# A change to a kernel

A Trainium2 kernel in Tile. Each change is traced through the code before it is run; then its result is given, and at the end why.

## The inputs

From the reference program:

~~~python
D_MODEL = 1024
BATCH = 1
SEQ = 1024
DEPTH = 2
GRID_W = 64
CTX_LEN = 256
N_FOURIER_GROUPS = 4
FOURIER_GROUP_DIM = D_MODEL // 8
FOURIER_WIDTH = N_FOURIER_GROUPS * FOURIER_GROUP_DIM
N_SGU_HEADS = 4
SGU_HEAD_DIM = D_MODEL // 8
SGU_WIDTH = N_SGU_HEADS * SGU_HEAD_DIM
CHUNK = 128
EVEN_IN_WIDTH = FOURIER_WIDTH + 2 * SGU_WIDTH
EVEN_OUT_WIDTH = FOURIER_WIDTH + SGU_WIDTH
NA_HEADS = 16
NA_HEAD_DIM = D_MODEL // NA_HEADS
WIN_H = 8
WIN_W = 16
D_FF = 2816
CONV_W = 3
N_MOD = 6
EPS = 1e-6
NEG_INF = -1e30
N_EVEN = (DEPTH + 1) // 2
N_ODD = DEPTH // 2
kernel_name = "hybrid_fourier_sgu_natten_dit"
_drawn_inputs = setup_inputs
def setup_inputs(seed: int = 0) -> dict:
    key = jax.random.key(seed)
    ks = jax.random.split(key, 24)
    nrm = jax.random.normal
    D = D_MODEL
    return {
        "x": nrm(ks[0], (BATCH, SEQ, D), jnp.float32),
        "c": nrm(ks[1], (BATCH, D), jnp.float32),
        "ctx": nrm(ks[2], (BATCH, CTX_LEN, D), jnp.float32),
        "c_ctx": nrm(ks[3], (D,), jnp.float32),
        "norm1_g": 1.0 + 0.1 * nrm(ks[4], (DEPTH, D), jnp.float32),
        "norm2_g": 1.0 + 0.1 * nrm(ks[5], (DEPTH, D), jnp.float32),
        "ada_w": 0.5 * D ** -0.5 * nrm(ks[6], (DEPTH, D, N_MOD * D), jnp.float32),
        "ada_b": 0.02 * nrm(ks[7], (DEPTH, N_MOD * D), jnp.float32),
        "even_w_in": D ** -0.5 * nrm(ks[8], (N_EVEN, D, EVEN_IN_WIDTH), jnp.float32),
        "even_w_s": CHUNK ** -0.5 * nrm(ks[9], (N_EVEN, N_SGU_HEADS, CHUNK, CHUNK), jnp.float32),
        "even_b_s": 1.0 + 0.1 * nrm(ks[10], (N_EVEN, N_SGU_HEADS, CHUNK), jnp.float32),
        "even_w_out": EVEN_OUT_WIDTH ** -0.5 * nrm(ks[11], (N_EVEN, EVEN_OUT_WIDTH, D), jnp.float32),
        "odd_w_qkv": D ** -0.5 * nrm(ks[12], (N_ODD, D, 3 * D), jnp.float32),
        "odd_q_g": 1.0 + 0.1 * nrm(ks[13], (N_ODD, NA_HEAD_DIM), jnp.float32),
        "odd_k_g": 1.0 + 0.1 * nrm(ks[14], (N_ODD, NA_HEAD_DIM), jnp.float32),
        "odd_rpb": 0.1 * nrm(ks[15], (N_ODD, NA_HEADS, 2 * WIN_H - 1, 2 * WIN_W - 1), jnp.float32),
        "odd_w_o": D ** -0.5 * nrm(ks[16], (N_ODD, D, D), jnp.float32),
        "ffn_w_up": D ** -0.5 * nrm(ks[17], (DEPTH, D, 2 * D_FF), jnp.float32),
        "ffn_conv_w": CONV_W ** -0.5 * nrm(ks[18], (DEPTH, CONV_W, D_FF), jnp.float32),
        "ffn_conv_b": 0.02 * nrm(ks[19], (DEPTH, D_FF), jnp.float32),
        "ffn_w_down": D_FF ** -0.5 * nrm(ks[20], (DEPTH, D_FF, D), jnp.float32),
    }
def setup_inputs(seed=0):
    import zlib
    import numpy as np
    out = dict(_drawn_inputs(seed))
    spreads = {}
    factors = {'ctx': 2.769,
     'even_b_s': 3.456,
     'odd_q_g': 8.0,
     'odd_k_g': 8.0,
     'odd_rpb': 29.066,
     'ffn_conv_b': 8.0}
    for name, (base, spread) in spreads.items():
        noise = np.random.default_rng([zlib.crc32(name.encode()), seed]).standard_normal(out[name].shape)
        drawn = base * np.exp(spread * noise) if base else spread * noise
        out[name] = __import__('jax').numpy.asarray(drawn.astype(out[name].dtype))
    for name, factor in factors.items():
        out[name] = (out[name] * factor).astype(out[name].dtype)
    return out
~~~

## The kernel

This version passes the check below. Parts that the changes do not touch are left out, as marked.

~~~python
import math
from contextlib import ExitStack
import concourse.bass as bass
import concourse.tile as tile
from concourse import mybir
from concourse.masks import make_identity
from concourse._compat import with_exitstack
F32 = mybir.dt.float32
F32R = mybir.dt.float32r
AF = mybir.ActivationFunctionType
ALU = mybir.AluOpType
PSUM = bass.MemoryType.PSUM
P = 128
D = 1024
KD = D // P
NL = 1024
NCX = 256
NMOD = 6
DFF = 2816
NF = DFF // P
# ... lines 21 to 25 left out
ROWS = 16
CB = 8
PASSES = ((0, 0), (0, 1), (1, 0))
def f32(ap):
    return ap.bitcast(F32)
class Half:
    def __init__(self, n, step, fresh, span, live, kept):
        self.n, self.step, self.fresh, self.span, self.live, self.kept = n, step, fresh, span, live, kept
HALVES = ((Half(256, 256, [(0, 0, 512, 0)], [(0, 0, 512, 0)], [(0, 0, 510, 0)], (508,)),
           Half(258, 258, [(0, 512, 512, 4)], [(0, 508, 516, 0)], [(0, 510, 514, 2)], (0,))),
          (Half(320, 324, [(0, 0, 512, 0), (1, 0, 128, 512)], [(0, 0, 512, 0), (1, 0, 128, 512)],
                [(0, 0, 510, 0), (1, 0, 126, 512)], (508, 636)),
           Half(324, 324, [(0, 512, 512, 4), (1, 128, 128, 520)], [(0, 508, 516, 0), (1, 124, 132, 516)],
                [(0, 510, 514, 2), (1, 126, 130, 518)], (0, 516))))
WIDTH = (4 * 258, 4 * 324)
# ... lines 41 to 47 stand in the diff
        return self.acc[:, NL:NL + NCX] if b == 2 else self.acc[:, b * 512:(b + 1) * 512]
    def add(self, k, b, x):
        self.n += 1
        self.lasts[b] = self.tmp[self.n % 2][:, :x.shape[1]]
        self.net.sq_add(k, self.cols(b), x, self.lasts[b])
    def get(self, b):
        return self.cols(b), self.lasts[b]
class Ffn:
# ... lines 56 to 70 stand in the diff
        self.w2 = net.width // 2
        self.acts, self.wds, self.raw, self.slots, self.hf = {}, {}, {}, {}, {}
# ... lines 73 to 83 stand in the diff
        lo = i // 14 * h.step
        return self.slabs[i % 14][:, lo:lo + h.n]
    def first_weights(self):
# ... lines 87 to 93 stand in the diff
        for j, a in enumerate(self.hfa):
            self.hf[j], self.hf[j + 4] = a[:, 0], a[:, 1]
        self.hf[3] = self.t([P, self.w2], "g", bufs=1)
        self.hf[7] = self.t([P, 8 * P], "wq", bufs=3)[:, :self.w2]
        for names in (("A00", "S2"), ("S1", "S4")):
            t = self.net.t(self.net.wpool, [P, 2, KD, P], "wh", F32R, bufs=2)
            for i, x in enumerate(names):
                self.slots[x] = t[:, :, 4 * i:4 * i + 4]
    def scaled(self, s, i, k, o, r):
        nc, net = self.nc, self.net
        st, lo, n, c = self.halves[s].fresh[i]
        sh, gs = net.mod[:, self.layer, st, 3, :], net.gs[:, self.layer, 1, st, :]
        nc.vector.scalar_tensor_tensor(o, self.xs[st][k][:, lo:lo + n], gs[:, k:k + 1], r, ALU.mult, ALU.mult)
        nc.scalar.activation(o, o, AF.Identity, bias=sh[:, k:k + 1])
    def first_norm(self, i):
        st, lo, n, c = self.halves[0].fresh[i]
        for k in range(KD):
# ... lines 111 to 169 stand in the diff
        op = nc.gpsimd.tensor_tensor
        raw = {}
        def load(i):
            t = net.t(net.wpool, [P, KD, P], "wr", bufs=2)
            lo = i * DFF + f * P
            nc.sync.dma_start(t, up[:, lo:lo + P].rearrange("(k p) n -> p k n", p=P))
            raw[f"A{i}0"], raw[f"A{i}1"] = t[:, 0:4], t[:, 4:8]
# ... lines 177 to 185 stand in the diff
                raw["S3"], raw["S2"] = raw["A10"], x
# ... lines 187 to 193 stand in the diff
        raw = self.t([P, 2, 512], "wrd")
        f, lo = j // 2 * 2, j % 2 * 512
# ... lines 196 to 214 stand in the diff
            self.soon = self.up_weights(1, self.slots)
            self.soon["load0"]()
# ... lines 217 to 352 stand in the diff
        self.uid = 0
    def nm(self, s):
        self.uid += 1
        return f"{s}_{self.uid}"
    def t(self, pool, shape, tag, dtype=F32, bufs=None):
        if bufs is None:
            bufs = self.psbufs.get(tag)
        kw = {} if bufs is None else {"bufs": bufs}
        return pool.tile(shape, dtype, tag=tag, name=self.nm(tag), **kw)
    def split(self, h, l, src, e=None):
        self.nc.scalar.activation(h, src, AF.Copy)
        return (e or self.nc.vector).tensor_tensor(l, src, f32(h), ALU.subtract)
    def raw_weights(self, src, tag="wr"):
        raw = self.t(self.wpool, [P, KD, P], tag, bufs=2)
        self.nc.sync.dma_start(raw, src.rearrange("(k p) n -> p k n", p=P))
        return raw
    def weights(self, src, raw=None, e=None):
        raw = self.raw_weights(src) if raw is None else raw
# ... lines 371 to 373 left out
    def proj(self, items, srcs, order=range(KD), by_block=False, hooks=None, apart=False):
        nc = self.nc
        order = list(order)
        hooks = hooks or {}
        if by_block:
            for i, s in enumerate(srcs):
                some = [(w, outs[i:i + 1]) for w, outs in items if len(outs) > i]
# ... lines 381 to 392 left out
    def mm3(self, out, l, r, first=True, last=True):
# ... lines 394 to 428 left out
        self.mod = self.t(cp, [P, 2, 2, NMOD, KD], "mod")
        self.gs = self.t(cp, [P, 2, 2, 2, KD], "gs")
        def early():
            c = k1()
            nc.scalar.activation(self.sT[:, :, 0], c[:, 0:8], AF.Silu)
            nc.scalar.activation(self.sT[:, :, 1], c[:, 8:16], AF.Silu)
            self.n1g, self.n2g, self.convb = c[:, 16:32], c[:, 32:48], c[:, 48:92]
            self.adab = k2()
# ... lines 437 to 455 left out
        acc = self.t(self.ps, [P, 512], "pq")
# ... lines 457 to 472 left out
        bias = self.adab[:, layer * 48 + j * 8:layer * 48 + j * 8 + 8].rearrange("p (q b) -> p q b", b=2)
# ... lines 474 to 487 left out
        acc = room()
# ... lines 489 to 523 left out
    def sq_add(self, k, acc, x, tmp):
        nc = self.nc
        nc.scalar.activation(acc if k == 0 else tmp, x, AF.Square)
        if 0 < k < KD - 1:
            nc.gpsimd.tensor_tensor(acc, acc, tmp, ALU.add)
    def presum(self, acc):
        pre = self.t(self.cpool, [P, 8], "pre", bufs=3)[:, :acc.shape[1] // P]
        self.nc.vector.tensor_copy(pre, self.colsum(acc))
        return pre
    def rstd_col(self, pre, last):
        nc = self.nc
        n = last.shape[1] // P
        col = self.t(self.cpool, [P, 8], "rcol", bufs=3)[:, :n]
        nc.vector.tensor_tensor(col, self.colsum(last), pre, ALU.add)
        nc.scalar.activation(col, col, AF.Sqrt, bias=self.eps)
        nc.vector.reciprocal(col, col)
        return col
    def roots(self, x):
        self.nc.scalar.activation(self.junk, x, AF.Sqrt, bias=self.eps, scale=0.0)
    def spread_to(self, out, col):
        for i in range(0, col.shape[1], 4):
            n = min(4, col.shape[1] - i)
# ... lines 546 to 552 stand in the diff
            for e, w, outs in mats:
                self.proj([(w, [outs[b]])], [srcs[b]], order, hooks=queue.pop(0) if queue else None)
                with self.tc.high_priority():
                    update(e, b, outs[b])
                    square(e, b)
            def sums(b=b):
                with self.tc.high_priority():
                    a, last = acc(b)
                    cols[b] = self.rstd_col(self.presum(a), last)
            def rest(b=b):
                with self.tc.high_priority():
# ... lines 564 to 575 stand in the diff
    def norm_block(self, xs, r, hs, layer, n, s, scratch):
        nc = self.nc
        sh = self.mod[:, layer, s, 0 if n == 0 else 3, :]
        gs = self.gs[:, layer, n, s, :]
        w = r.shape[1]
        ts = {}
        def scaled(k):
            ts[k] = scratch()[:, :w]
            nc.vector.scalar_tensor_tensor(ts[k], xs[k], gs[:, k:k + 1], r, ALU.mult, ALU.mult)
        ahead = 1
        for k in range(KD + ahead):
            if k < KD:
                scaled(k)
                nc.scalar.activation(hs[k][0], ts[k], AF.Identity, bias=sh[:, k:k + 1])
            if k >= ahead:
                j = k - ahead
                nc.vector.scalar_tensor_tensor(hs[j][1], ts[j], sh[:, j:j + 1], f32(hs[j][0]), ALU.add, ALU.subtract)
    def blocks(self, xl, xc, h):
        res = []
        for st, x, lo, n, c, ho in ((0, xl, 0, 512, 0, self.lat), (0, xl, 512, 512, 512, self.lat + 512),
                                    (1, xc, 0, NCX, NL, 0)):
            if x is not None:
                res.append((slice(c, c + n), st, [t[:, lo:lo + n] for t in x],
                            h and [[p[:, ho:ho + n] for p in hk] for hk in h]))
        return res
    def operand(self, i):
        tag, bufs = ("hs", 14) if i < 7 else ("hx", 2)
# ... lines 603 to 607 left out
    def srcs(self, h, ctx):
        cols = [slice(self.lat + lo, self.lat + lo + 512) for lo in (0, 512)] + [slice(0, NCX)] * ctx
        return [lambda k, p, c=c: h[k][p][:, c] for c in cols]
    def even(self, h, ada, spill, ws, hooks, close):
# ... lines 612 to 615 left out
        def go(*cols, ws=None, hooks=None, fill=0):
            hooks = hooks or {}
# ... lines 618 to 634 left out
        first = go(8, 9, ws=ws, hooks=hooks)
        with self.tc.issue_after(self.loaded.ins):
            raw = self.raw_weights(w_in[:, 10 * P:11 * P])
        ws = [self.weights(None, raw)]
# ... lines 639 to 718 left out
        ws = [self.weights(w_in[:, g * P:(g + 1) * P]) for g in range(2)]
# ... lines 720 to 783 left out
        for (f, L, ps, tb, ar, ac, mid, _), es, e in zip(streams, eo, em):
# ... lines 785 to 800 left out
        for (f, L, ps, tb, ar, ac, _, end), st, ms in zip(streams, sts, mss):
# ... lines 802 to 825 left out
        sp = self.t(pool, [P, 2, n], f"hsp{n}", F32R, bufs=1)
# ... lines 827 to 839 left out
    def cols(self, ap):
        return ap.rearrange("p (r cb c) -> p cb r c", cb=CB, c=8)
# ... lines 842 to 894 left out
        todo = []
# ... lines 896 to 945 left out
        self.bias = {}
# ... lines 947 to 959 left out
        raw = self.t(self.att0, [P, ROWS, 3, 8], "braw")
# ... lines 961 to 974 left out
        for lo, n, k0, m in ((896, 2, 1, mr), (0, 3, 0, mi), (640, 2, 0, mr)):
# ... lines 976 to 978 left out
    def attention(self, pool, first, xl):
        nc = self.nc
        self.att1 = pool
        tiles, st, ph, sums = {0: first}, {}, {}, {}
        oo, of, todo, wide, scaled, done, first_scores = [], [], [], [], [], [], []
# ... lines 984 to 1037 left out
        def high(hd, cb):
            tl, v = st[hd, cb]
            nc.scalar.activation(v[:, 0], tl, AF.Copy)
        def low(hd, cb):
            tl, v = st.pop((hd, cb))
            nc.vector.tensor_tensor(v[:, 1], tl, f32(v[:, 0]), ALU.subtract)
# ... lines 1044 to 1099 left out
        def scale(steady=False):
# ... lines 1101 to 1109 left out
        def split(steady=False):
            pr, j = done.pop()
            o, h, l = (chunk(t[:, 0:NL], j) for t in (of[pr], oo[pr][0], oo[pr][1]))
            if steady:
                nc.gpsimd.tensor_copy(h, o)
            else:
                nc.scalar.activation(h, o, AF.Copy)
            nc.gpsimd.tensor_tensor(l, o, f32(h), ALU.subtract)
        order = (('S0', 0), ('w1', 3), ('H0', 1), ('L1', 4), ('R0', 0), ('F0', 2), ('T1', 1), ('E0', 1), ('F1', 2), ('A1', 4), ('T0', 0), ('c0', 2), ('S1', 0), ('X1', 2), ('V1', 3), ('M0', 0), ('w0', 2), ('c1', 2), ('E1', 1), ('Y1', 2))
# ... lines 1119 to 1122 left out
        engines = mybir.EngineType
        proj = []
        sums[0] = self.t(pool, [P, CB, 2], "sums", bufs=2)
# ... lines 1126 to 1133 left out
        with self.tc.manual_schedule(engines={engines.PE, engines.DVE, engines.Activation}):
            for i in range(n + max(lag for _, lag in order)):
# ... lines 1136 to 1153 left out
                if i == n - 12:
                    raw = self.raw_weights(self.a["odd_w_o"][0][:, 0:P], "wh")
# ... lines 1156 to 1163 left out
            while done or todo or wide:
                if done:
                    split()
                    continue
                if not wide:
                    widen()
                spread(self.t(self.ps, [P, NL], "st"))
                scale()
                split()
            project(KD - 1)
            nc.vector.scalar_tensor_tensor(xl[0], proj[1], self.mod[:, 1, 0, 2, 0:1], xl[0], ALU.mult, ALU.add)
        return oo
    def run(self, out):
        nc, tc, a = self.nc, self.tc, self.a
        dr = tc.dram_tile
        xd = dr([KD, P, NL + NCX], F32, name="xd")
# ... lines 1180 to 1186 stand in the diff
        self.psbufs = {"ps": 2, "pq": 4}
        self.cpool = self.ctx.enter_context(pool(name="cpool", bufs=1))
        self.wpool = self.ctx.enter_context(pool(name="wpool", bufs=2))
        with tc.using_default_side("right"):
            self.xpool = self.ctx.enter_context(pool(name="xpool", bufs=8))
# ... lines 1192 to 1195 left out
        self.hpool = cstack.enter_context(pool(name="hpool0", bufs=1))
        self.width, self.lat = WIDTH[1], NCX
# ... lines 1198 to 1202 left out
        with pool(name="psa", bufs=2, space=PSUM) as self.ps:
            xl, xc = [self.xl() for _ in range(KD)], [self.xc() for _ in range(KD)]
            sstack = ExitStack()
            sp = sstack.enter_context(pool(name="start", bufs=1))
            early, late = self.setup(mp)
# ... lines 1208 to 1214 left out
            acc = self.t(sp, [P, T], "acc")
            h = [self.operand(i) for i in range(KD)]
            blks = self.blocks(xl, xc, h)
            def turn(i, k):
                n = len(xn[i])
                pt = self.t(self.ps, [P, 512], "pq")
                for j in range(n):
                    nc.tensor.transpose(pt[:, j * P:(j + 1) * P], xn[i][j][:, k * P:(k + 1) * P], self.ident)
                if i == 0:
                    nc.vector.tensor_copy(blks[i][2][k], pt[:, :n * P])
                else:
                    nc.scalar.activation(blks[i][2][k], pt[:, :n * P], AF.Copy)
# ... lines 1227 to 1238 left out
            def room():
                return self.t(mp, [P, 512], "adaw", bufs=6)
# ... lines 1241 to 1297 left out
            xl, xc, items = [], [], []
            fstack = ExitStack()
            hooks = {1: lambda: next(work), 4: lambda: (next(work), operand(3, f[3]))}
            for d in range(KD):
                x1, x2 = self.xl(), self.xc()
# ... lines 1303 to 1313 left out
                def update(e, i, out):
                    c, st, xs, _ = blks[i]
                    nc.vector.scalar_tensor_tensor(xs[e], out, self.mod[:, 0, st, 2, e:e + 1], xs[e],
                                                   ALU.mult, ALU.add)
                if d == KD - 1:
# ... lines 1319 to 1323 left out
                    hooks = self.finish(items, self.srcs(y, True), order, update, ffn, sq.get,
                                        lambda e, i: sq.add(e, i, blks[i][2][e]))
                    break
                self.proj([it[1:] for it in items], self.srcs(y, True), order=order, hooks=hooks)
                if d == 0:
                    fp = fstack.enter_context(pool(name="ffn0", bufs=1))
                    more = rest(chunks[6:], lambda: self.t(fp, [P, D], "wd", bufs=4))
                    hooks = {i: lambda: next(more, None) for i in range(KD)}
                    ffn = Ffn(self, 0, (xl, xc), [t for k in order[:7] for t in y[k]], fp)
                    sq = ffn.sq
                for e, w, outs in items:
                    for i in range(3):
                        update(e, i, outs[i])
                        sq.add(e, i, blks[i][2][e])
                items = []
        self.psbufs = {"pq": 8}
        with pool(name="psb", bufs=2, space=PSUM) as self.ps:
            h = [[ffn.slabs[2 * k + q] for q in range(2)] for k in range(KD - 1)]
            wide, cols = [], []
# ... lines 1343 to 1351 stand in the diff
                cols.append(self.rstd_col(self.presum(acc), tmp))
            def early():
                h.append(self.operand(KD - 1))
                r = self.t(fp, [P, 4, P], "ws", bufs=1).rearrange("p k n -> p (k n)")
                self.spread_to(r, cols[0])
                yield
                with tc.issue_after(ffn.tail.ins):
# ... lines 1359 to 1365 stand in the diff
                o, c = room(d, b), 0
                for x, t0, n in late[0][b]:
                    nc.scalar.activation(o[:, c:c + n], x[d][:, t0:t0 + n], AF.Square)
                    c += n
                if 0 < d < KD - 1:
                    nc.gpsimd.tensor_tensor(room(0, b), room(0, b), o, ALU.add)
            def room(d, b):
                n = 384 + 128 * b
                if d == 0 or (d == KD - 1 and b == 0):
                    lo = 384 * b if d == 0 else 896
                    return wide[0][:, lo:lo + n]
                return wide[1][:, d % 2 * 648:d % 2 * 648 + n]
            def sums(b):
                cols.append(self.rstd_col(self.presum(room(0, b)), room(KD - 1, b)))
            def norm(b):
                self.spread_to(room(0, b), cols[b + 1])
                for x, st, t0, n, c in late[1][b]:
# ... lines 1383 to 1396 left out
            first = []
# ... lines 1398 to 1404 left out
        self.hpool = self.ctx.enter_context(pool(name="hpool1", bufs=1))
        self.width, self.lat = WIDTH[0], 0
# ... lines 1407 to 1410 left out
        with pool(name="psd", bufs=2, space=PSUM, reuse_waits="tile") as self.ps, pool(name="ffn1", bufs=1) as fp:
            ffn = Ffn(self, 1, (xl,), [t for k in range(KD - 1) for t in o[k]], fp)
            sq = ffn.sq
            blks = self.blocks(xl, None, None)
            def update(e, i, out):
                xs = blks[i][2]
                nc.vector.scalar_tensor_tensor(xs[e], out, self.mod[:, 1, 0, 2, e:e + 1], xs[e], ALU.mult, ALU.add)
# ... lines 1418 to 1453 left out
            def early():
                for d in range(KD):
                    emit(d, 0, 384)
                    yield
            def done(d, b):
                if d > 0:
                    emit(d - 1, *((384, 256), (640, 384))[b])
                if d == KD - 1:
                    emit(d, *((384, 256), (640, 384))[b])
# ... lines 1463 to 1511 left out
    outs = []
# ... lines 1513 to 1519 left out
~~~

## The check

Each version is built for the chip and then run in the instruction-level simulator with its race detector on. The run must end, and the outputs must be finite and agree with the reference within bounds. A version can fail by a data race, a semaphore race, a deadlock, NaN or inf, wrong values, a read of memory that it has not written, or a refusal by the build. The simulator fills memory that was never written with NaN and refuses most reads of bytes that still belong to an earlier tile. Tile gives a tile its slot at its first write; tiles of one tag take their slots in the order in which the code first writes them, while other ready work may be reordered; a deadlock over slots is found when the kernel is built. The race detector takes semaphore waits and drains, with what follows from them, as order. Queue order serves between TensorE's matmuls and transposes, except in the row-tile case below; on another engine it does not order a compute instruction's write after an earlier compute instruction's read, whatever the distance. It also counts as data races, when nothing orders them, two engines on one PSUM bank and 32-partition quadrant, reads included; two matmuls from different row tiles of one tiling mode into one bank and quadrant; and two Pool instructions in which different Q7 cores both read or both write the same 16 partitions, the cores being counted from each operand's start partition. A wait on an engine's compute instruction covers its earlier compute instructions. Most reads of SBUF or PSUM bytes last written under another tensor's name are refused, padding included.

## Change 1, to the kernel above

~~~diff
--- before.py
+++ after.py
@@ -41,7 +41,7 @@
 class Squares:
     def __init__(self, net, pool):
         self.net, self.lasts, self.n = net, {}, 0
-        self.acc = f32(net.t(pool, [P, 2, net.width // 2], "act", F32R, bufs=4)).rearrange("p a b -> p (a b)")
+        self.acc = net.t(pool, [P, net.width], "sq", bufs=1)
         t = net.t(pool, [P, D], "wrd")
         self.tmp = t[:, 0:512], t[:, 512:1024]
     def cols(self, b):
@@ -56,15 +56,19 @@
     OPS = ("B00", "B10", "B11", "T1", "T2", "T3", "N4")
     PROD = dict(P1=("A00", "B00"), P2=("A01", "B10"), P3=("S4", "B11"), P4=("A11", "N4"), P5=("S1", "T1"),
                 P6=("S2", "T2"), P7=("S3", "T3"))
-    ORDER = ("P1", "P2", "P6", "P5", "P7", "P4", "P3")
-    FEED = dict(P2=("A00",), P6=("A01",), P5=("S2",), P7=("S1", "load0"), P4=("S3", "A11", "load1"), P3=("S4", "s"))
-    AFTER = dict(P5=1, P4=1, P3=2)
-    AFTER2 = dict(P4=1, P3=3)
-    ORDER0 = ("P1", "P2", "P3", "P5", "P6", "P7", "P4")
-    FEED0 = dict(P1=("A00",), P2=("A01",), P5=("S1",), P6=("S2", "load0"), P7=("S3",), P4=("A11", "load1", "S4", "s"))
-    FEED1 = dict(P6=("A00", "A01"), P5=("S2",), P7=("S1", "load0"), P4=("S3", "A11", "load1"), P3=("S4", "s"))
-    BESIDE = {1: (1, 3, 6), 2: (1, 2, 4, 5, 6), 3: (1, 2, 4, 5, 6)}
-    POOL = ("A00", "A01", "A11")
+    STEADY = ("P1", "X2-", "P2", "c00", "silu-", "mul-", "hA00", "P6", "acth-", "c00+", "actl-", "P5", "U", "hA01",
+              "lA00", "X3-", "P7", "hS1", "lS1", "D0", "V", "c11+", "lA01", "P4", "hS2", "hS3", "X0", "lS2", "D1", "c10",
+              "lS3", "load0", "hA11", "P3", "lA11", "load1", "X1", "N", "prep", "D2", "hS4", "c01+", "gate", "lS4", "taps", "D3", "s")
+    START = ("P1", "first", "hA00", "lA00", "oT1", "P2", "c00", "hA01", "lA01", "c00+", "P3", "oT2", "sums", "P1+", "oT3",
+             "hS1", "lS1", "c00++", "P2+", "c00p+", "P5", "oN4", "hS2", "lS2", "prep", "P6", "U", "load0", "c01+", "P7", "V",
+             "c11+", "hS3", "lS3", "c01p5", "P4", "c10", "hA11", "lA11", "gate", "load1", "hS4", "taps", "lS4", "s")
+    SECOND = ("P6", "silu-", "hA00", "U", "mul-", "P5", "acth-", "hA01", "lA00", "actl-", "P7", "hS1", "lS1", "V", "c11+",
+              "lA01", "prep", "P4", "hS2", "hS3", "lS2", "c10", "lS3", "load0", "hA11", "P3", "lA11", "load1", "hS4",
+              "c01+", "gate", "lS4", "taps", "s")
+    FREED = dict(P1="B00", P2="B10", P6="T2", P5="T1", P7="T3", P4="N4", P3="B11")
+    TURN = ("O0", "oB10", "silu-", "mul-", "w0", "O1", "acth-", "actl-", "w1", "oT2", "M04", "M05", "M14", "Y4", "M06",
+            "M15", "Y5", "oT1", "M07", "M16", "Y6", "M17", "D0", "Y7", "oT3", "X0", "D1", "D2", "X1", "oN4", "D3")
+    KEPT = ("B00", "B10", "B11", "T3", "T1", "N4", "T2")
     def __init__(self, net, layer, xs, slabs, pool):
         self.net, self.nc, self.layer, self.xs, self.slabs, self.pool = net, net.nc, layer, xs, slabs, pool
         self.halves = HALVES[len(xs) - 1]
@@ -73,11 +77,12 @@
         self.halo = net.t(pool, [P, KD, 2, 4], "halo")
         self.nd = net.nd[len(xs) - 1]
         self.hfa = [f32(self.act()) for _ in range(3)]
+        self.rx = self.t([P, P], "rx", bufs=1) if len(xs) > 1 else None
         self.sq = Squares(net, pool)
     def t(self, shape, tag, dtype=F32, bufs=None):
         return self.net.t(self.pool, shape, tag, dtype, bufs)
     def act(self):
-        return self.t([P, 2, self.w2], "act", F32R, 4)
+        return self.t([P, 2, self.w2], "act", F32R, 3)
     def part(self, s, op, k, q):
         i = (self.OPS.index(op) * 4 + k) * 2 + q
         h = self.halves[s]
@@ -87,7 +92,7 @@
         first = {x: self.t([P, 2, 4, P], "wd", F32R, 4) for x in ("A00", "S1", "S4", "S2")}
         for x in ("A01", "S3"):
             first[x] = self.slots[x] = self.t([P, 2, 4, P], "wq", F32R, 3)
-        self.first, self.busy = (self.up_weights(0, first), first), False
+        self.first = self.up_weights(0, first), first
         for x in ("load0", "load1", "s", "A00", "S2", "S1", "S4", "A01", "S3"):
             self.first[0][x]()
     def begin(self):
@@ -111,59 +116,79 @@
             self.scaled(0, i, k, self.hf[k][:, c:c + n], self.sq.cols(2 * i)[:, 0:n])
     def ahead(self):
         nc, net = self.nc, self.net
-        free = self.sq.cols(0)
-        for i, (a, b) in enumerate(zip(self.halves[0].kept, self.halves[1].kept)):
-            nc.sync.dma_start(self.nd[:, :, b:b + 4].rearrange("k p n -> p k n"), self.halo[:, :, i])
-        for i, (st, lo, n, c) in enumerate(self.halves[1].fresh):
-            r = self.sq.cols(i + 1)
-            if i == 0:
-                net.spread_to(r, self.cols[1])
-            else:
-                r = r[:, n:2 * n]
-            for k in range(KD):
-                m = k % (512 // n) * n
-                self.scaled(1, i, k, free[:, m:m + n], r)
-                nc.sync.dma_start(self.nd[k, :, c:c + n], free[:, m:m + n])
-                if i == 0 or k % 2:
-                    yield
-    def operands(self, s):
-        nc, net = self.nc, self.net
-        h = self.halves[s]
+        h = self.halves[1]
+        acc = self.sq.acc
+        m = h.n // 2 if len(self.xs) > 1 else h.n
+        if len(self.xs) > 1:
+            tmp, r = acc[:, 0:4 * m], [acc[:, 4 * m:4 * m + 512], self.rx]
+            net.spread_to(self.rx, self.cols[2][:, 1:2])
+        else:
+            tmp, r = self.t([P, 4 * m], "next", bufs=1), [acc[:, 512:1024]]
+        net.spread_to(r[0], self.cols[1])
+        b01, b00, b10, b11 = tmp = [tmp[:, i * m:(i + 1) * m] for i in range(4)]
+        yield
+        for j in range(4):
+            for q in range(h.n // m):
+                for k, x in ((j, (b00, b01)), (j + 4, (b10, b11))):
+                    for i in range(2):
+                        lo = i * h.n + q * m
+                        for c, t in zip(h.kept, range(2)):
+                            a, b = max(lo, c), min(lo + m, c + 4)
+                            if a < b:
+                                nc.scalar.activation(x[i][:, a - lo:b - lo], self.halo[:, k, t, a - c:b - c], AF.Copy)
+                        for t, (st, t0, n, c) in enumerate(h.fresh):
+                            a, b = max(lo, c), min(lo + m, c + n)
+                            if a < b:
+                                o = x[i][:, a - lo:b - lo]
+                                sh, gs = net.mod[:, self.layer, st, 3, :], net.gs[:, self.layer, 1, st, :]
+                                nc.vector.scalar_tensor_tensor(o, self.xs[st][k][:, t0 + a - c:t0 + b - c], gs[:, k:k + 1],
+                                                               r[t][:, a - c:b - c], ALU.mult, ALU.mult)
+                                nc.scalar.activation(o, o, AF.Identity, bias=sh[:, k:k + 1])
+                to = self.nd[:, j, :, q * m:(q + 1) * m]
+                for i, x in enumerate((b00, b10, b11)):
+                    nc.sync.dma_start(to[i], x)
+                yield
+                for o, x, y in ((b00, b01, b00), (b01, b11, b01), (b11, b11, b00), (b10, b10, b11)):
+                    nc.vector.tensor_tensor(o, x, y, ALU.subtract)
+                for i, x in enumerate(tmp):
+                    nc.sync.dma_start(to[3 + i], x)
+                yield
+    def bring(self, op):
+        for j in range(4):
+            x = self.part(1, op, j, 1)
+            self.nc.sync.dma_start(f32(x), self.nd[self.KEPT.index(op), j, :, :self.halves[1].n])
+    def parted(self, op):
+        for j in range(4):
+            hi, lo = self.part(1, op, j, 0), self.part(1, op, j, 1)
+            self.net.split(hi, lo, f32(lo))
+    def operands(self):
+        nc = self.nc
+        h = self.halves[0]
         n = h.n
-        later = []
+        self.late = {}
+        x = {j: (self.hf[j][:, :n], self.hf[j][:, n:2 * n], self.hf[j + 4][:, :n], self.hf[j + 4][:, n:2 * n]) for j in range(4)}
         def split(op, j, x):
-            net.split(self.part(s, op, j, 0), self.part(s, op, j, 1), x, nc.gpsimd if s == 1 and op in ("N4", "T3", "T2") else None)
-        def sub(o, x, y):
-            nc.gpsimd.tensor_tensor(o, x, y, ALU.subtract)
+            self.net.split(self.part(0, op, j, 0), self.part(0, op, j, 1), x)
         for j in range(4):
-            if s == 1:
-                a = net.t(net.hpool, [P, net.width], "hx", bufs=2)
-                self.hf[j], self.hf[j + 4] = a[:, :self.w2], a[:, self.w2:]
-                nc.sync.dma_start(a.rearrange("p (q n) -> p q n", q=2),
-                                  self.nd.rearrange("(q j) p n -> j p q n", j=4)[j])
-            else:
-                for k in (j, j + 4):
-                    for i, c in enumerate(h.kept):
-                        nc.gpsimd.tensor_copy(self.halo[:, k, i], self.hf[k][:, c:c + 4])
-            x0, x1 = self.hf[j], self.hf[j + 4]
-            b00, b01, b10, b11 = x0[:, :n], x0[:, n:2 * n], x1[:, :n], x1[:, n:2 * n]
-            split("B00", j, b00)
-            split("B10", j, b10)
-            split("B11", j, b11)
-            sub(b00, b01, b00)
-            sub(b01, b11, b01)
-            sub(b11, b11, b00)
-            sub(b10, b10, b11)
-            late = (("T1", b00), ("T2", b11), ("T3", b01), ("N4", b10))
-            if s == 0:
-                later += [(op, j, x) for op, x in late if op != "T1" or j > 1]
-                late = late[:j < 2]
-            for op, x in late:
-                split(op, j, x)
-            yield
-        for op, j, x in sorted(later, key=lambda i: self.OPS.index(i[0])):
-            split(op, j, x)
-        yield
+            for i, c in enumerate(h.kept):
+                if j < 3:
+                    nc.scalar.activation(self.halo[:, j::4, i], self.hfa[j][:, :, c:c + 4], AF.Copy)
+                else:
+                    for k in (j, j + 4):
+                        nc.scalar.activation(self.halo[:, k, i], self.hf[k][:, c:c + 4], AF.Copy)
+            split("B00", j, x[j][0])
+        for op, i in (("B10", 2), ("B11", 3)):
+            for j in range(4):
+                split(op, j, x[j][i])
+        for j in range(4):
+            b00, b01, b10, b11 = x[j]
+            for o, a, b in ((b00, b01, b00), (b01, b11, b01), (b11, b11, b00), (b10, b10, b11)):
+                nc.vector.tensor_tensor(o, a, b, ALU.subtract)
+            for op, o in (("T1", b00), ("T2", b11), ("T3", b01), ("N4", b10)):
+                if op == "T1" and j < 2:
+                    split(op, j, o)
+                else:
+                    self.late.setdefault(op, []).append(lambda op=op, j=j, o=o: split(op, j, o))
     def up_weights(self, f, slots):
         nc, net = self.nc, self.net
         up = net.a["ffn_w_up"][self.layer]
@@ -177,9 +202,11 @@
         def rows():
             raw["S1"] = self.t([P, 4, P], "ws", bufs=1)
             op(raw["S1"], raw["A10"], raw["A11"], ALU.add)
-        def split(name):
+        def high(name):
+            nc.scalar.activation(slots[name][:, 0], raw[name], AF.Copy)
+        def low(name):
             x = raw[name]
-            net.split(slots[name][:, 0], slots[name][:, 1], x, nc.gpsimd if self.busy and name in self.POOL else None)
+            nc.vector.tensor_tensor(slots[name][:, 1], x, f32(slots[name][:, 0]), ALU.subtract)
             if name == "A00":
                 op(raw["A10"], x, raw["A10"], ALU.subtract)
                 op(x, raw["S1"], x, ALU.subtract)
@@ -187,7 +214,9 @@
             if name == "S1":
                 op(x, raw["A01"], raw["S2"], ALU.subtract)
                 raw["S4"] = x
-        steps = {x: lambda x=x: split(x) for x in ("A00", "S2", "S1", "S4", "A01", "S3", "A11")}
+        steps = {}
+        for x in ("A00", "S2", "S1", "S4", "A01", "S3", "A11"):
+            steps.update({"h" + x: lambda x=x: high(x), "l" + x: lambda x=x: low(x), x: lambda x=x: (high(x), low(x))})
         steps.update(load0=lambda: load(0), load1=lambda: load(1), s=rows)
         return steps
     def fetch(self, j):
@@ -196,19 +225,23 @@
         self.nc.sync.dma_start(raw, self.net.a["ffn_w_down"][self.layer][f * P:(f + 2) * P, lo:lo + 512]
                                .rearrange("(t p) n -> p t n", p=P))
         self.raw[j] = raw
-    def down_weights(self, j):
-        raw = self.raw.pop(j)
-        self.wds[j] = []
-        for i in range(2):
+    def down_weights(self, j, some=(0, 1)):
+        raw = self.raw[j]
+        self.wds.setdefault(j, [])
+        for i in some:
             wd = self.t([P, 2, 4, P], "wd", F32R, 4)
             self.net.split(wd[:, 0], wd[:, 1], raw[:, i].rearrange("p (d n) -> p d n", n=P))
             self.wds[j].append(wd)
-    def up(self, s, f, hooks, downs, prep, beside):
+    def prep(self, j):
+        if j > 0:
+            self.down_weights(j - 1)
+        if j < NF:
+            self.fetch(j)
+    def up(self, s, f, norm):
         nc, net = self.nc, self.net
         h = self.halves[s]
         n = h.n
         g0 = s * NF + f
-        self.busy = len(downs) > 0
         if g0 == 0:
             now, w = self.first
             self.slots["A11"] = self.t([P, 2, 4, P], "wq", F32R, 3)
@@ -217,136 +250,178 @@
         else:
             w = self.slots
         soon = self.soon if g0 + 1 < 2 * NF else {}
-        steps = dict(soon) if g0 + 1 < 2 * NF else {}
+        ops = dict(soon)
         for x in ("load0", "load1", "s"):
-            steps.pop(x, None)
+            ops.pop(x, None)
         if g0 + 2 < 2 * NF:
             self.soon = self.up_weights((f + 2) % NF, self.slots)
-            steps.update((x, self.soon[x]) for x in ("load0", "load1", "s"))
-        gv = net.t(net.hpool, [P, net.width], "hx", bufs=2)
-        C0, C1 = gv[:, :2 * n], gv[:, self.w2:self.w2 + 2 * n]
-        c00, c01, c10, c11 = C0[:, :n], C0[:, n:], C1[:, :n], C1[:, n:]
+            ops.update((x, self.soon[x]) for x in ("load0", "load1", "s"))
         cw, layer = net.convw[self.layer], self.layer
-        g = self.t([P, self.w2], "g", bufs=1)[:, :2 * n]
+        x = {}
+        def room():
+            gv = net.t(net.hpool, [P, net.width], "hx", bufs=2)
+            C0, C1 = gv[:, :2 * n], gv[:, self.w2:self.w2 + 2 * n]
+            x.update(C0=C0, C1=C1, c00=C0[:, :n], c01=C0[:, n:], c10=C1[:, :n], c11=C1[:, n:])
         def product(p):
+            if p == "P1":
+                room()
             wn, bn = self.PROD[p]
-            o = net.t(net.ps, [P, 512], "pq" if p in ("P2", "P5") else "pq")[:, :n]
+            onto = self.ONTO.get(p) if g0 or p != "P3" else None
+            o = net.t(net.ps, [P, 512], "pq")[:, :n] if onto is None else x[onto]
             for k in range(4):
                 for i, (wp, sp) in enumerate(PASSES):
-                    nc.tensor.matmul(o, w[wn][:, wp, k], self.part(s, bn, k, sp), start=(k == 0 and i == 0),
-                                     stop=(k == 3 and i == 2))
-            return o
-        def add(o, x, y):
-            nc.vector.tensor_tensor(o, x, y, ALU.add)
+                    nc.tensor.matmul(o, w[wn][:, wp, k], self.part(s, bn, k, sp),
+                                     start=(onto is None and k == 0 and i == 0), stop=(k == 3 and i == 2),
+                                     skip_group_check=onto is not None)
+            x[p] = o
+        def first():
+            w["A11"] = self.t([P, 2, 4, P], "wd", F32R, 4)
+            for st in (now["A11"], soon["load1"], soon["s"]):
+                st()
+        def add(o, a, b):
+            return lambda: nc.vector.tensor_tensor(x[o], x[a], x[b], ALU.add)
+        def copy(o, a):
+            return lambda: nc.scalar.activation(x[o], x[a], AF.Copy)
         def gate():
-            w0, w1, w2 = (cw[:, j * NF + f:j * NF + f + 1] for j in range(3))
-            nc.scalar.activation(g, C0, AF.Identity, bias=net.convb[:, layer * NF + f:layer * NF + f + 1], scale=w1)
+            x["g"] = self.t([P, self.w2], "g", bufs=1)[:, :2 * n]
+            nc.scalar.activation(x["g"], x["C0"], AF.Identity, bias=net.convb[:, layer * NF + f:layer * NF + f + 1],
+                                 scale=cw[:, NF + f:NF + f + 1])
+        def taps():
+            g, C0 = x["g"], x["C0"]
+            w0, _, w2 = (cw[:, j * NF + f:j * NF + f + 1] for j in range(3))
             for _, _, m, c in h.span:
                 nc.vector.scalar_tensor_tensor(g[:, c + 1:c + m], C0[:, c:c + m - 1], w0, g[:, c + 1:c + m],
                                                ALU.mult, ALU.add)
                 nc.vector.scalar_tensor_tensor(g[:, c:c + m - 1], C0[:, c + 1:c + m], w2, g[:, c:c + m - 1],
                                                ALU.mult, ALU.add)
-            nc.scalar.activation(g, g, AF.Silu)
-        x = {}
-        todo = [("P1", lambda: nc.scalar.activation(c00, x["P1"], AF.Copy)),
-                ("P1 P6", lambda: add(c10, x["P6"], c00)),
-                ("P6 P2", lambda: add(c00, c00, x["P2"])),
-                ("P6 P5", lambda: add(c01, x["P5"], c10)),
-                ("P6 P5 P7", lambda: add(c10, c10, x["P7"])),
-                ("P6 P5 P7", lambda: add(c11, c10, x["P5"])),
-                ("P6 P5 P7 P4", lambda: add(c10, c10, x["P4"])),
-                ("P6 P5 P3", lambda: add(c01, c01, x["P3"])),
-                ("P6 P5 P3 P2", gate)]
-        order, feed = (self.ORDER if f else self.ORDER0, self.FEED if f >= 2 - s else (self.FEED0, self.FEED1)[f])
-        cut = 3 - f if f < 2 and s == 0 else 7
-        for i, p in enumerate(order):
-            if i == cut:
-                yield
-            x[p] = product(p)
-            if g0 == i == 0:
-                w["A11"] = self.t([P, 2, 4, P], "wd", F32R, 4)
-                for st in (now["A11"], soon["load1"], soon["s"]):
-                    st()
-            if i in hooks:
-                hooks[i]()
-            if i == 2:
-                prep()
-            if i in beside:
-                beside[i]()
-            for it in [it for it in todo if set(it[0].split()) <= set(x)]:
-                todo.remove(it)
-                with net.tc.high_priority():
-                    it[1]()
-            m = (self.AFTER if f != 2 else self.AFTER2).get(p, 0)
-            for fn in downs[:m]:
-                fn()
-            downs = downs[m:]
-            for st in feed.get(p, ()):
-                if st in steps:
-                    steps[st]()
-        act = self.acts[f] = self.act()
-        with net.tc.high_priority():
-            nc.vector.tensor_tensor(g, g, C1, ALU.mult)
-            self.tail = net.split(act[:, 0, :2 * h.n], act[:, 1, :2 * h.n], g)
+        def high():
+            self.acts[f] = self.act()
+            nc.scalar.activation(self.acts[f][:, 0, :2 * h.n], x["g"], AF.Copy)
+        def low():
+            a = self.acts[f]
+            self.tail = nc.vector.tensor_tensor(a[:, 1, :2 * h.n], x["g"], f32(a[:, 0, :2 * h.n]), ALU.subtract)
+        def down(d):
+            x["X%d" % d] = self.down(s, f - 2, f % 2 * 4 + d, None, True)
+        ops.update({p: lambda p=p: product(p) for p in self.PROD})
+        ops.update({"c00": copy("c00", "P1"), "c00+": add("c00", "c00", "P2"), "U": copy("c01", "P6"),
+                    "V": copy("c10", "P7"), "c11+": add("c11", "c10", "P5"), "c10": copy("c10", "P4"),
+                    "c01+": add("c01", "c01", "P3"), "c01p5": add("c01", "c01", "P5"), "gate": gate, "taps": taps,
+                    "silu": lambda: nc.scalar.activation(x["g"], x["g"], AF.Silu),
+                    "mul": lambda: nc.vector.tensor_tensor(x["g"], x["g"], x["C1"], ALU.mult), "acth": high, "actl": low,
+                    "prep": lambda: self.prep(f), "first": first, "N": lambda: next(norm, None)})
+        if 2 <= f < NF - 1:
+            for d in range(4):
+                ops["D%d" % d] = lambda d=d: down(d)
+                ops["X%d" % d] = lambda d=d: x["X%d" % d]()
+        return ops
+    ONTO = dict(P6="P1", P7="P6", P4="P7", P3="P5")
     def blocks(self, s):
         n = self.halves[s].n
         return [(0, 2 * n)] if 2 * n <= 512 else [(0, n), (n, n)]
-    def down(self, s, j, d, blocks=None):
+    def take(self, s, d, out):
         nc, net = self.nc, self.net
-        fs = j // 2 * 2, j // 2 * 2 + 1
-        h = self.halves[s]
-        for lo, m in blocks or self.blocks(s):
-            pd = net.t(net.ps, [P, 512], "pq")[:, :m]
-            for i, f in enumerate(fs):
-                for pi, (wp, sp) in enumerate(PASSES):
-                    nc.tensor.matmul(pd, self.wds[j][i][:, wp, d % 4], self.acts[f][:, sp, lo:lo + m],
-                                     start=(i == 0 and pi == 0), stop=(i == len(fs) - 1 and pi == 2))
-            for st, t0, num, c in h.live:
+        for lo, m, pd in out:
+            for st, t0, num, c in self.halves[s].live:
                 a, b = max(lo, c), min(lo + m, c + num)
                 if a < b:
                     x = self.xs[st][d][:, t0 + a - c:t0 + b - c]
                     nc.vector.scalar_tensor_tensor(x, pd[:, a - lo:b - lo], net.mod[:, self.layer, st, 5, d:d + 1], x,
                                                    ALU.mult, ALU.add)
+    def down_part(self, j, i, d, out, first, last):
+        f = j // 2 * 2 + i
+        for lo, m, pd in out:
+            for pi, (wp, sp) in enumerate(PASSES):
+                self.nc.tensor.matmul(pd, self.wds[j][i][:, wp, d % 4], self.acts[f][:, sp, lo:lo + m],
+                                      start=(first and pi == 0), stop=(last and pi == 2))
+    def outs(self, s, blocks=None):
+        return [(lo, m, self.net.t(self.net.ps, [P, 512], "pq")[:, :m]) for lo, m in blocks or self.blocks(s)]
+    def down(self, s, j, d, blocks=None, later=False):
+        out = []
+        for blk in blocks or self.blocks(s):
+            o = self.outs(s, [blk])
+            for i in range(2):
+                self.down_part(j, i, d, o, i == 0, i == 1)
+            out += o
+        if later:
+            return lambda: self.take(s, d, out)
+        self.take(s, d, out)
+    def turn(self):
+        open_, ops = {}, {}
+        def begin(i):
+            for d in range(4, KD):
+                if i == 0:
+                    open_[d] = self.outs(0)
+                self.down_part(NF - 3, i, d, open_[d], i == 0, False)
+        def last(d):
+            ops["X%d" % d] = self.down(0, NF - 2, d, None, True)
+        for i in range(2):
+            ops["O%d" % i] = lambda i=i: begin(i)
+            ops["w%d" % i] = lambda i=i: self.down_weights(NF - 1, (i,))
+            for d in range(4, KD):
+                ops["M%d%d" % (i, d)] = lambda i=i, d=d: self.down_part(NF - 1, i, d, open_[d], False, i == 1)
+        for d in range(4, KD):
+            ops["Y%d" % d] = lambda d=d: self.take(0, d, open_[d])
+        for d in range(4):
+            ops["D%d" % d] = lambda d=d: last(d)
+        ops.update(("o" + op, lambda op=op: self.parted(op)) for op in self.OPS)
+        return ops
     def run(self, hooks, beside, early, done):
-        def prep(j):
-            if j > 0:
-                with self.net.tc.high_priority():
-                    self.down_weights(j - 1)
-            if j < NF:
-                self.fetch(j)
-        for s, norm in ((0, self.ahead()), (1, beside)):
-            if s == 1:
-                next(beside, None)
-            ups = []
-            for f in range(NF):
-                ups.append(self.up(s, f, hooks, [lambda d=d, j=f - 2: self.down(s, j, j % 2 * 4 + d) for d in range(4)]
-                                   if 2 <= f < NF - 1 else [], lambda f=f: prep(f),
-                                   {i: lambda: next(norm, None) for i in self.BESIDE.get(f, ())}))
-                hooks = {}
-                if f < 2 and s == 0:
-                    next(ups[f])
-                if f or s:
-                    for one in ups:
-                        for _ in one:
-                            pass
-                    ups = []
-            side = self.operands(1) if s == 0 else early()
-            for d in range(4, KD):
-                self.down(s, NF - 3, d)
-                next(side, None)
-            prep(NF)
-            for b, block in enumerate(self.blocks(s) if s else [None]):
-                for d in range(KD):
-                    self.down(s, NF - 2 + d // 4, d, block and [block])
-                    if s:
-                        if d == 0:
-                            for _ in side:
-                                pass
-                        done(d, b)
-                    elif d % 3 == 0:
-                        next(side, None)
-            for _ in side:
-                pass
+        engines = mybir.EngineType
+        old = {}
+        def emit(toks, ops):
+            for x in toks:
+                if x[-1] == "-":
+                    if x[:-1] in old:
+                        old[x[:-1]]()
+                elif x in ops:
+                    ops[x]()
+        with self.net.tc.manual_schedule(engines={engines.PE, engines.DVE, engines.Activation, engines.Pool}):
+            for s, norm in ((0, self.ahead()), (1, beside)):
+                for f in range(NF):
+                    none = iter(())
+                    if s == 0 and f == 0:
+                        ops, nxt = self.up(0, 0, none), None
+                        for k, fns in self.late.items():
+                            ops["o" + k] = lambda fns=fns: [fn() for fn in fns]
+                        ops["sums"] = hooks[1]
+                        for x in self.START:
+                            if x in ("P1+", "c00++", "P2+", "c00p+"):
+                                nxt = nxt or self.up(0, 1, none)
+                                nxt[{"P1+": "P1", "c00++": "c00", "P2+": "P2", "c00p+": "c00+"}[x]]()
+                            else:
+                                ops[x]()
+                        old = ops
+                        continue
+                    ops = nxt if s == 0 and f == 1 else self.up(s, f, norm if s or f > 2 else none)
+                    toks = self.SECOND if s == 0 and f == 1 else self.STEADY
+                    if s == 0 and f == NF - 1:
+                        ops = dict(ops)
+                        for p, op in self.FREED.items():
+                            ops[p] = lambda fn=ops[p], op=op: (fn(), self.bring(op))
+                        ops["D0"] = lambda: self.parted("B00")
+                    if s == 1 and f == 0:
+                        ops["X0"] = lambda: self.parted("B11")
+                    emit(toks, ops)
+                    old = ops
+                if s == 0:
+                    ops = self.turn()
+                    emit(self.TURN, ops)
+                    old = ops
+        with self.net.tc.high_priority():
+            for x in ("silu", "mul", "acth", "actl"):
+                old[x]()
+        side = early()
+        for d in range(4, KD):
+            self.down(1, NF - 3, d)
+            next(side, None)
+        self.prep(NF)
+        for b, block in enumerate(self.blocks(1)):
+            for d in range(KD):
+                self.down(1, NF - 2 + d // 4, d, [block])
+                if d == 0:
+                    for _ in side:
+                        pass
+                done(d, b)
 class Net:
     def __init__(self, ctx, tc, a):
         self.ctx, self.tc, self.nc, self.a = ctx, tc, tc.nc, a
@@ -546,7 +621,7 @@
             pm = self.spread(col[:, i:i + n], n)
             self.nc.scalar.activation(out[:, i * P:i * P + pm.shape[1]], pm, AF.Copy)
     def finish(self, mats, srcs, order, update, ffn, acc, square):
-        queue, cols, left = [], {}, []
+        queue, cols = [], {}
         self.roots(acc(0)[0][:, 0:1])
         seq = (0, 2, 1) if len(srcs) == 3 else (0, 1)
         for b in seq:
@@ -564,12 +639,8 @@
                     self.spread_to(acc(b)[0], cols[b])
                 ffn.first_norm(b // 2)
                 if b == seq[-2]:
-                    left.append(ffn.operands(0))
-                    for _ in range(4):
-                        next(left[0])
+                    ffn.operands()
             if b == seq[-1]:
-                for _ in left[0]:
-                    pass
                 ffn.cols = cols
                 return {1: sums}
             queue = [{2: sums, 5: rest}] if b == seq[-2] else [{5: sums}, {5: rest}]
@@ -1180,7 +1251,7 @@
         self.kd = dr([NPAIR, 2, P, NL + NCX], F32, name="kd")
         self.vd = dr([HEADS, P, 20 * HD], F32, name="vd")
         self.qd = dr([NPAIR, 2, P, NL], F32, name="qd")
-        self.nd = [dr([KD, P, w // 2], F32, name=f"nd{i}") for i, w in enumerate(WIDTH)]
+        self.nd = [dr([7, 4, P, w // 4], F32, name=f"nd{i}") for i, w in enumerate(WIDTH)]
         self.bd = dr([HEADS, ROWS, 8, 384], F32, name="bd")
         T = NL + NCX
         pool = tc.tile_pool
@@ -1343,9 +1414,10 @@
             def scratch():
                 return self.t(fp, [P, 8 * P], "wq", bufs=3)
             def beside():
-                e = f32(ffn.act()).rearrange("p a b -> p (a b)")
+                e = ffn.t([P, self.width], "sq", bufs=1)
                 acc, tmp = e[:, 0:512], e[:, 512:1024]
-                yield
+                for _ in range(2):
+                    yield
                 for k in range(KD):
                     self.sq_add(k, acc, xl[k][:, 0:512], tmp)
                     yield
@@ -1359,7 +1431,7 @@
                     self.norm_block([x[:, 0:508] for x in xl], r[:, 0:508],
                                     [[p[:, NCX:NCX + 508] for p in hk] for hk in h], 1, 0, 0, scratch)
                 yield
-                wide.extend(f32(ffn.act()).rearrange("p a b -> p (a b)") for _ in range(2))
+                wide.extend((ffn.t([P, self.width], "sq", bufs=1), f32(ffn.act()).rearrange("p a b -> p (a b)")))
             late = ([((xl, 448, 384),), ((xl, 768, 256), (xc, 0, NCX))],
                     [((xl, 0, 508, 324, 60),), ((xl, 0, 832, 192, 64), (xc, 1, 0, NCX, 256))])
             def done(d, b):
~~~

### Trace

1. Hunks, in order.
- `Squares.acc`: own F32 tag "sq", bufs=1, instead of an "act" slot.
- Token lists `STEADY`, `START`, `SECOND`, `TURN`, `FREED`, `KEPT` replace the order tables.
- New tile `rx`; "act" bufs 4 to 3; `busy` dropped.
- `ahead`: builds seven operands in `tmp`, stores them to `nd`; new tag "next". `bring` loads them into the F32R low parts, `parted` splits in place.
- `operands`: half 0 only; halo copies on ScalarE, subtracts on VectorE, late splits kept in `self.late`.
- `up_weights`, `down_weights`: splits cut into high and low steps (`up_weights`) and by tile (`down_weights`).
- `up`: returns ops; `ONTO` chains matmuls with `start=False` onto an earlier "pq" tile.
- `down`, `take`, `turn`: deferred evacuation, more "pq" tiles open.
- `run`: one `manual_schedule` over PE, DVE, ACT, Pool.
- `finish`: calls `operands()` once. `nd` becomes [7, 4, P, w//4].
- `beside`, `wide`: use tag "sq"; one more yield.

2. Algebra of the chains. S1=A10+A11, S3=A00-A10, S2=S1-A00, S4=A01-S2. Old: c00=P1+P2, c01=P1+P6+P5+P3, c10=P1+P6+P7+P4, c11=P1+P6+P7+P5. In `STEADY`: bank X takes P1, "c00" copies it, "c00+" adds P2. P6 goes onto X, "U" gives c01=P1+P6. P7 goes onto X, "V" gives c10=P1+P6+P7, "c11+" adds bank Y=P5 before P3 lands there. P4 goes onto X, "c10" copies. P3 goes onto Y, "c01+" gives P1+P6+P5+P3. All four agree. In `START`, `onto` is None for P3 (`g0` is 0), and "c01+" plus "c01p5" supply both terms.

3. Written-bits. Could another `start=True` clear X's bits? The Trainium skill, PSUM — Partial Sum Buffer, says the first-matmul flag clears only the output's bank, that ScalarE and VectorE accesses leave the bits alone, and that a synchronised read in mid-group is allowed. Each "pq" tile is [P, 512] fp32, a whole bank, and P1 set the bits on the same `[:, :n]` columns. The reads and the following accumulations touch one tile, so Tile orders them. `skip_group_check` is set exactly for these matmuls.

4. PSUM slots, layer 0, "pq": 8, n=320, two blocks per `down`. One iteration allocates P1, P2, P5 and 8 down banks. Live at "P1": D2 and D3 of the previous trip (4) plus P1 =5. "X2-" frees 2; P2 is freed by "c00+"; P5 makes 4; "X3-" leaves X, Y; D0 makes 4; "X0" precedes D1; "c10" frees X; "X1" precedes D2; D2, D3 with Y freed by "c01+" end at 4 or 5. Each releasing read is emitted before the write that needs the slot. In `TURN`: O0 opens 4 x 2 = 8 banks. At f=21 there are no D ops, "X2-" and "X3-" drained f=20, "c10" and "c01+" drained X and Y, so all 8 are free. D0 follows Y4, Y5, Y6 (6 free); D0, D1, D2 with X0 between fit; D3 follows X1. D2 and D3 are drained by "X2-", "X3-" of s=1, f=0, since `old` holds X2 and X3. The `psbufs` of layer 1 is left out; with n=256 or 258 the peak is no higher.

5. "act", bufs=3. `hfa` takes all three. acts[0] is first written at "acth-" in `SECOND`, acts[1] at f=2, acts[2] at f=3. All late splits reading `hfa` ("oT1" to "oN4") sit in `START`, earlier. acts[3] at f=4 needs acts[0]'s slot; last readers are D0..D3 of f=3 (j=1, acts 0 and 1), emitted before. acts[21] in `TURN` needs acts[18], read last at f=19 and f=19's pair j=17 uses 16, 17; correction: j=18 at f=20 and j=19 in O0/O1 read acts 18, 19. So at "acth-" in `TURN`, acts 18, 19, 20 hold the slots. "O0" reads acts[18] last and precedes "acth-". The slot is free in time. acts[0] of s=1 comes at f=1, after `TURN` read 20 and 21.

6. "wd", bufs=4. "prep" at f writes wds[f-1] (2 tiles) and needs wds[f-3]'s slots, last read by D3 of f-1, earlier. In `TURN`, "w0" needs wds[19][0], read by "O0" before; "w1" needs wds[19][1], read by "O1" before. `fetch(21)` ran at f=21, so `raw[21]` exists. At s=1, f=0, `prep(0)` only fetches. At the start `first` holds four "wd" tiles and `first()` wants a fifth for A11, after P1 released A00; the same release existed under `g0 == i == 0`, and P1 precedes it in token order. `prep(1)` in `SECOND` follows all f=0 products.

7. "g", bufs=1, and "hx", bufs=2. "gate" of f follows "actl-" of f-1. At f=0 it follows "oN4", the last reader of `hf[3]`. `room()` of f needs gv of f-2, read last by "mul-" in f-1. `hf[7]` on "wq" is freed at "oN4"; the "wq" tiles A01, S3 and `hf[7]` fill three slots, and `slots["A11"]` is first written at "hA11" near the end of `START`, after P2 and P7 released theirs.

8. Weight slots overwritten for f+1: "hA00" after P1, "hA01" after P2, "hS1" after P5, "hS2" after P6, "hS3" after P7, "hA11" after P4, "hS4" after P3. S2, S3 are formed in "lA00" before "hS2"; S4 in "lS1". "load0" of f+2 on "wr" follows "lA01" and "lA00"... raw S2 aliases the A00 raw tile, read by "lS2" before "load0". S3 aliases A10 raw; "load1" follows "lS3", "lA11". "s" needs "ws", freed by "lS4". Each order holds.

9. `ahead` trips. Layer 0: m=162, tmp is acc[0:648], r[0] acc[648:1160], within 1296. Yields: 1 + 4x2x2 = 17; "N" runs at f=3..21, 19 calls. Layer 1: 1 + 8 = 9. Coverage, n=324: kept 0..3 and 516..519, fresh 4..515 and 520..647, all 648 columns. Layer 1: 0..3 and 4..515 of 516. `cols[2][:, 1:2]` is the second 128 context tokens; `cols[seq[-1]]` is set by "sums" in `START`. r overwrites acc after `first_norm` read it. `tmp` is the list [b01, b00, b10, b11]; after the subtracts b01=T3, b00=T1, b10=N4, b11=T2, matching `KEPT[3:]`. In layer 1 h.n=258 fills w//4=258.

10. `bring` and `parted`. Each op is brought after the last f=21 product that reads it; "B00" is parted at the "D0" token, after P1; B10, T2, T1, T3, N4 in `TURN`; B11 at "X0" of s=1, f=0, before P3. Half-1 parts use step 324 or 258; for layer 1 half 0 uses step 256 and half 1 258. With i//14 in 0..3, a part for i//14=0 then spans 0..257 and overlaps the old neighbour at 256..257, slab i%14, index i+14. Bringing B00 low (i=1,3,5,7) overwrites 2 columns of i=15 (B10, k=3), 17, 19, 21 (B11 low, half 0). P2 and P3 of f=21 read these later than "P1" and its `bring("B00")`. Tile orders these conflicting accesses in program order, so P2 and P3 read half-1 B00 data in the first two columns of those low parts. `parted("B00")` writes the high parts i=0,2,4,6 over i=14 (B10, P2 done) and 16, 18, 20 (B11 high), before P3. So P3 of f=21 in layer 1 has tokens 0, 1 of its block wrong for k=0..2 at full magnitude, and for k=3 through `bring("B10")`. Layer 0: step 324 in both halves, no overlap. Later `bring`s write each part whole, so half 1 is intact.

11. The overlap is ordered, finite and under the slab's own name: no race, no NaN. It corrupts c01 and c00 (and T1, T3, N4 inputs likewise) for a few tokens at one of 22 chunks, an order-one error there in a kernel built for near-fp32 accuracy.

12. Space: layer 0 trades one act slot (5184 B) for "sq" (5184 B) plus `rx` 512 B; layer 1 adds "next" 4128 B. The total cannot be formed. `beside` needs 2+8 calls plus one; 22 are available. `bring` writes F32R slabs through an F32 view that `parted` overwrites before any half-1 matmul reads that part.

13. Weighing. No slot cycle appears in the traced tokens. A refusal for space or for the DMA view is possible but unshown. The stride mismatch in layer 1 is certain on every schedule, so wrong values are expected.

Verdict before the run: it gives wrong values (chance of passing: 14 in 100).

### Result

The version deadlocked.

~~~text
DeadlockException: Deadlock detected!
Tile wrd_675_4818 (needed by I-4819, InstDMACopy from kernel.py::225) is waiting for a slot of tag 'wrd' of pool 'ffn0' (bufs=1); all of that tag's slots are held by wrd_653_4604.
Tile wr_691_4996 (needed by I-4997, InstDMACopy from kernel.py::200) is waiting for a slot of tag 'wr' of pool 'wpool' (bufs=2); all of that tag's slots are held by wr_669_4782, wr_670_4798.
Tile wd_673_4812 (needed by I-4813, InstActivation from kernel.py::438) is waiting for a slot of tag 'wd' of pool 'ffn0' (bufs=4); all of that tag's slots are held by wd_633_4392, wd_634_4395, wd_651_4598, wd_652_4601.
Tile ws_681_4857 (needed by I-4858, InstTensorTensor from kernel.py::204) is waiting for a slot of tag 'ws' of pool 'ffn0' (bufs=1); all of that tag's slots are held by ws_659_4643.
If the tiles on a line above must be live at the same time, raise bufs= for their tag or give some of them another tag.
  line 1588, in kernel: with _tile.TileContext(nc, schedule_with_timeline_sim=True) as tc:
~~~

## Trying a fix

In pool ffn0, wd_673_4812 is the first tile of `down_weights(2)` at f=3 of half 0. wd_633, wd_634 are `wds[0]`; wd_651, wd_652 are `wds[1]`. D3 of f=2 should release `wds[0]`, but `self.wds.setdefault(j, [])` replaced `self.wds[j] = []`. Half 1 therefore appends its tiles as entries 2 and 3, while `down_part` reads `self.wds[j][i]` with i 0 or 1: the half-0 tiles. They stay live across halves, so four slots cannot suffice; wrd_675, ws_681 and wr_691 queue behind that split. The list must restart with entry 0, still allowing `w0` then `w1`; more bufs would keep half 1 on the half-0 tiles. Separately, step 10's layer-1 overlap needs one step for both halves: 258, filling `WIDTH[0]`.

~~~diff
--- before.py
+++ after.py
@@ -32,5 +32,5 @@
     def __init__(self, n, step, fresh, span, live, kept):
         self.n, self.step, self.fresh, self.span, self.live, self.kept = n, step, fresh, span, live, kept
-HALVES = ((Half(256, 256, [(0, 0, 512, 0)], [(0, 0, 512, 0)], [(0, 0, 510, 0)], (508,)),
+HALVES = ((Half(256, 258, [(0, 0, 512, 0)], [(0, 0, 512, 0)], [(0, 0, 510, 0)], (508,)),
            Half(258, 258, [(0, 512, 512, 4)], [(0, 508, 516, 0)], [(0, 510, 514, 2)], (0,))),
           (Half(320, 324, [(0, 0, 512, 0), (1, 0, 128, 512)], [(0, 0, 512, 0), (1, 0, 128, 512)],
@@ -228,5 +228,6 @@
     def down_weights(self, j, some=(0, 1)):
         raw = self.raw[j]
-        self.wds.setdefault(j, [])
+        if 0 in some:
+            self.wds[j] = []
         for i in some:
             wd = self.t([P, 2, 4, P], "wd", F32R, 4)
~~~

Each half now reads its own two tiles, so D3 of f=2 is the last use of wd_633 and wd_634. With step 258 the last half-0 part ends at 3*258+256=1030 of 1032 columns and no longer meets another part's half-1 data. Risks remain beyond f=3: act with three slots, the single sq tile shared with left-out code, and races or slot cycles at `TURN` that the first stop hid. The printed orders look sound. Chance of passing: 72 in 100.

The patched version passed the check.

The run confirms that restarting the list removes the deadlock, and that the build and simulation then end within bounds; the patched version was not run on a chip. The patch cures the fault and adds no order beyond what the slots need. It gives up no part of the change. The step hunk alters only the 256-column packing of layer 1's half 0, which the kernel had before the change. That step hunk was never run alone and is not proven needed. Emptying `self.wds` in `run` after `TURN` would also serve.

## Why change 1 failed

A tag's slot is held until the last access to its tile in the whole program, and "wd" has bufs=4. In the passing kernel the reset `self.wds[j] = []` protected these lines: each half read its own tiles. Keeping every half-0 tile for half 1 would need 44 tiles of 4096 B, 176 KiB per partition.

On a chip. The build stops while the instructions are being ordered, so no program exists and nothing reaches a chip.

The trace in hindsight. Step 6 went wrong: "needs wds[f-3]'s slots, last read by D3 of f-1". It assumed that each half reads its own tiles; step 1 reduced the hunk to "splits cut into high and low steps" and missed the dropped reset. Step 6's claims on "w0" and "w1" and step 13's "No slot cycle appears" fall with it.

Step 8's list holds for `STEADY` and `SECOND` but not for all of `START`, where "hS1" and "hS2" come before P5 and P6. That is harmless, because the first chunk reads S1 and S2 from "wd" tiles of its own, not from `self.slots`.

Step 7 has two harmless slips. The last reader of `hf[3]` is "oT3" (b01), since "oN4" reads b10 in `hf[7]`. A11 takes the slot of `hf[7]`, since the "wq" tiles A01 and S3 stay in `self.slots` and are not released by P2 and P7.

The overlap of steps 10 and 11 stands on a recount: `bring("B00")` covers two columns of parts 15, 17, 19 and 21 in layer 1. The bounds are not printed, and no run shown measures the error that step 11 calls order-one. The patched version removes the overlap.

To carry over. When a change turns a reset of a dict or list of tiles into `setdefault` or a plain append, run the second pass of the outer loop and name the tile object that each index reads. A stale entry moves that tile's last reader and must be counted against the tag's `bufs`.
